# A change to a kernel

A Trainium2 kernel in Tile for eight cores. Each change is traced through the code before it is run; then its result is given, and at the end why.

## The inputs

From the reference program:

~~~python
D_MODEL = 2048
BATCH = 1
SEQ = 256
DEPTH = 2
N_HEADS = 16
HEAD_DIM = 128
N_KV_HEADS = 4
Q_GROUP = N_HEADS // N_KV_HEADS
ATT_WIDTH = N_HEADS * HEAD_DIM
KV_WIDTH = N_KV_HEADS * HEAD_DIM
MOBA_BLOCK = 256
MOBA_TOPK = 3
Q_CHUNK = 128
SWA_WINDOW = 128
SWA_BLOCK = 128
NUM_BUCKETS = 32
MAX_DISTANCE = 128
D_FF = 5504
CONV_WIDTH = 3
N_A_LAYERS = DEPTH // 2
N_B_LAYERS = DEPTH - N_A_LAYERS
ALPHA = (2.0 * DEPTH) ** 0.25
BETA = (8.0 * DEPTH) ** -0.25
LN_EPS = 1e-5
NEG = -1e30
kernel_name = "yoco_moba_swa_convffn_deepnorm"
_drawn_inputs = setup_float32
def setup_float32(seed: int = 0) -> dict:
    key = jax.random.key(0)
    ks = jax.random.split(key, 16)
    f32 = jnp.float32
    nrm = lambda k, shape, s: jax.random.normal(k, shape, f32) * s
    x = nrm(ks[0], (BATCH, SEQ, D_MODEL), 1.0)
    rel_bias = nrm(ks[1], (NUM_BUCKETS, N_HEADS), 0.5)
    qkv_scale = jnp.concatenate([jnp.ones((2 * ATT_WIDTH,), f32), jnp.full((ATT_WIDTH,), BETA, f32)])
    moba_w_qkv = nrm(ks[2], (N_A_LAYERS, D_MODEL, 3 * ATT_WIDTH), D_MODEL ** -0.5) * qkv_scale
    moba_w_o = nrm(ks[3], (N_A_LAYERS, ATT_WIDTH, D_MODEL), BETA * ATT_WIDTH ** -0.5)
    kv_scale = jnp.concatenate([jnp.ones((KV_WIDTH,), f32), jnp.full((KV_WIDTH,), BETA, f32)])
    swa_w_kv = nrm(ks[4], (D_MODEL, 2 * KV_WIDTH), D_MODEL ** -0.5) * kv_scale
    swa_w_q = nrm(ks[5], (N_B_LAYERS, D_MODEL, ATT_WIDTH), D_MODEL ** -0.5)
    swa_sinks = nrm(ks[6], (N_B_LAYERS, N_HEADS), 1.0)
    swa_w_o = nrm(ks[7], (N_B_LAYERS, ATT_WIDTH, D_MODEL), BETA * ATT_WIDTH ** -0.5)
    ffn_w_up = nrm(ks[8], (DEPTH, D_MODEL, 2 * D_FF), D_MODEL ** -0.5)
    ffn_conv_w = nrm(ks[9], (DEPTH, CONV_WIDTH, 2 * D_FF), CONV_WIDTH ** -0.5)
    ffn_conv_b = nrm(ks[10], (DEPTH, 2 * D_FF), 0.01)
    ffn_w_down = nrm(ks[11], (DEPTH, D_FF, D_MODEL), BETA * D_FF ** -0.5)
    ln_g = 1.0 + nrm(ks[12], (DEPTH, 2, D_MODEL), 0.02)
    ln_b = nrm(ks[13], (DEPTH, 2, D_MODEL), 0.02)
    return {"x": x, "rel_bias": rel_bias, "moba_w_qkv": moba_w_qkv, "moba_w_o": moba_w_o,
            "swa_w_kv": swa_w_kv, "swa_w_q": swa_w_q, "swa_sinks": swa_sinks, "swa_w_o": swa_w_o,
            "ffn_w_up": ffn_w_up, "ffn_conv_w": ffn_conv_w, "ffn_conv_b": ffn_conv_b,
            "ffn_w_down": ffn_w_down, "ln_g": ln_g, "ln_b": ln_b}
def setup_float32(seed=0):
    import zlib
    import numpy as np
    out = dict(_drawn_inputs(seed))
    spreads = {}
    factors = {'swa_sinks': 25.728, 'ffn_conv_b': 8.0, 'rel_bias': 2.822, 'swa_w_q': 2.747}
    for name, (base, spread) in spreads.items():
        noise = np.random.default_rng([zlib.crc32(name.encode()), seed]).standard_normal(out[name].shape)
        drawn = base * np.exp(spread * noise) if base else spread * noise
        out[name] = __import__('jax').numpy.asarray(drawn.astype(out[name].dtype))
    for name, factor in factors.items():
        out[name] = (out[name] * factor).astype(out[name].dtype)
    return out
def setup_inputs():
    return {k: jnp.asarray(v).astype(jnp.bfloat16) for k, v in setup_float32(0).items()}
~~~

## The kernel

This version passes the check below. Lines that stand in the diff are not repeated here, as marked.

~~~python
import math
import ml_dtypes
import numpy as np
import concourse.bass as bass
from concourse import mybir
BF = mybir.dt.bfloat16
F32 = mybir.dt.float32
ACT = mybir.ActivationFunctionType
ALU = mybir.AluOpType
AX = mybir.AxisListType
GROUPS = [list(range(8))]
ALL8 = ("core_a", "core_b", "hbm")
D = 2048
KT = 16
HD = 128
DFF = 5504
CH = 688
ALPHA = 4.0 ** 0.25
EPS = 1e-5
# ... lines 20 to 25 stand in the diff
        "moba_w_o": (None, ALL8, None),
        "swa_w_q": (None, None, ALL8),
        "swa_sinks": (None, ALL8),
        "swa_w_o": (None, ALL8, None),
        "ffn_w_down": (None, ALL8, None),
    }
def _bucket(n):
    n = max(n, 0)
    if n < 16:
        return n
    big = 16 + int(np.float32(np.log(np.float32(n) / np.float32(16))) / np.float32(math.log(8.0)) * np.float32(16))
    return min(big, 31)
def _onehot():
    oh = np.zeros((33, 2, NV), np.float32)
    for i in range(NV):
        d = 255 - i
        oh[_bucket(d), :, i] = 1.0
        if d < 0:
            oh[32, :, i] = NEG
        if d >= 128:
            oh[32, 1, i] = NEG
    return oh.astype(ml_dtypes.bfloat16)
def kernel(tc, ins, outs):
    nc = tc.nc
    out = outs[0]
    V, S, T, G = nc.vector, nc.scalar, nc.tensor, nc.gpsimd
    ident_d = nc.inline_tensor(np.eye(128, dtype=np.float32).astype(ml_dtypes.bfloat16), name="ident_d")
# ... lines 53 to 59 stand in the diff
    sel_d = nc.inline_tensor(sel_np.astype(ml_dtypes.bfloat16), name="sel_d")
    oh_d = nc.inline_tensor(_onehot(), name="oh_d")
    skew_d = nc.dram_tensor("skew_d", [128, 4 * NV], BF, kind="Internal")
    with (
        tc.sbuf_pool(name="wt", bufs=1) as wt,
        tc.sbuf_pool(name="cst", bufs=1) as cst,
        tc.sbuf_pool(name="act", bufs=2) as sb,
# ... lines 67 to 83 stand in the diff
            if len(chain) >= dep:
                tc.add_manual_dep(
                    ins_.ins, chain[-dep].ins.name,
                    mybir.DependencyInfo(mybir.DependencyClass.Sync, mybir.DependencyReason.DATA),
# ... lines 88 to 98 stand in the diff
        nc.scalar.dma_start(out=ident[:], in_=ident_d[:])
        oh = scr1[0:33, 3072:3072 + 2 * NV].rearrange("p (a n) -> p a n", a=2)
# ... lines 101 to 107 stand in the diff
        sel = cst.tile([8, 128], BF, name="sel")
        nc.scalar.dma_start(out=sel[:], in_=sel_d[:])
# ... lines 110 to 117 stand in the diff
        wk0 = wt.tile([128, KT, 256], BF, tag="wb", name="wk0")
# ... lines 119 to 132 stand in the diff
        gb = cst.tile([128, 8, 256], BF, name="gb")
        crow = scr1[0:8, 0:2 * CH].rearrange("p (a n) -> p a n", a=2)
        gbrow = scr1[0:8, 4096:6144].rearrange("p (j i f) -> p j i f", j=2, i=4)
        def load_small():
            nc.scalar.dma_start(
                out=crow[0:6, :, :],
                in_=ins["ffn_conv_w"].rearrange("l j (g f) -> (l j) g f", g=2)[:, :, bass.ds(pida * CH, CH)],
            )
            nc.scalar.dma_start(
                out=crow[6:8, :, :],
                in_=ins["ffn_conv_b"].rearrange("l (g f) -> l g f", g=2)[:, :, bass.ds(pida * CH, CH)],
            )
            for j, nm in enumerate(("ln_g", "ln_b")):
                nc.scalar.dma_start(out=gbrow[:, j], in_=ins[nm].rearrange("l i (c f) -> c (l i) f", c=8))
            for hf in range(2):
                nc.scalar.dma_start(
                    out=hres[hf][:],
                    in_=x[0, bass.ds(pida * 16 + hf * 128, 16), :].rearrange("t (c f) -> c t f", c=8),
                )
        def load_up(l):
            g = wt.tile([128, KT, CH], BF, tag=f"ug{l}", name=f"upg{l}")
            v = wt.tile([128, KT, CH], BF, tag=f"uv{l}", name=f"upv{l}")
            src = ins["ffn_w_up"][l].rearrange("(k p) f -> p k f", p=128)
# ... lines 156 to 162 stand in the diff
            b = wt.tile([128, 2, D], BF, tag="uv0" if l else "wc", name=f"dnb{l}")
            src = ins["ffn_w_down"][l]
            for k in range(4):
# ... lines 166 to 172 stand in the diff
        wup[0] = load_up(0)
        wdn[0] = load_down(0)
# ... lines 175 to 195 stand in the diff
        kTs = [cst.tile([128, 2, 256], BF, name="kT0"), cst.tile([128, 1, 256], BF, name="kT1")]
        vts = [cst.tile([128, 2, 256], BF, name="vt0"), cst.tile([128, 2, 128], BF, name="vt1")]
# ... lines 198 to 225 stand in the diff
                for gi in range(2):
                    T.transpose(cps[0:n, 2 * i + gi, :], crow[:, gi, i * 128:i * 128 + n], ident[0:8, 0:8])
            for gi in range(2):
                T.transpose(cps[64 * gi:64 * gi + 64, 10, :], crow[:, gi, 624:688], ident[0:8, 0:8])
# ... lines 230 to 236 stand in the diff
                    S.copy(gb[:, 4 * j + 2 * i:4 * j + 2 * i + 2, :], p_[:].rearrange("p (a f) -> p a f", a=2))
        def src(l, hf, k):
            if l == 0:
                return xT[hf][:, k, :]
            return hT[hf][:, :, k * 16:(k + 1) * 16]
        def ksrc(hf, k):
# ... lines 243 to 273 stand in the diff
                    T.matmul(vp[:], lhsT=src(l, hf, k), rhs=wv0[:, k, :], start=k == 0, stop=k == KT - 1)
                else:
                    T.matmul(vp[:], lhsT=wkv1[:, 1, k, :], rhs=src(l, hf, k), start=k == 0, stop=k == KT - 1)
            if l == 0:
                S.copy(vts[l][:, hf, :], vp[:])
            else:
                vT = sb.tile([128, 128], BF, tag="vT", name="vT")
                S.copy(vT[:], vp[:])
                vT_[hf] = vT
        vT_ = [None, None]
        def g_attn(l, hf, res):
# ... lines 285 to 325 stand in the diff
                    v_ = vts[l][:, b, h * 128:(h + 1) * 128] if l == 0 else vts[l][:, b, :]
                    T.matmul(op[:, h, :], lhsT=v_, rhs=PT[:, h, b, :], start=b == 0, stop=b == nb - 1)
# ... lines 328 to 353 stand in the diff
            t2 = sb.tile([128, 2, 256], BF, tag="t2", bufs=1, name="t2")
            V.tensor_tensor(t2[:], t4[:, 0:2, :], t4[:, 2:4, :], ALU.add)
            red = sb.tile([128, 256], F32, tag="red", bufs=1, name="red")
            V.tensor_tensor(red[:], t2[:, 0, :], t2[:, 1, :], ALU.add)
# ... lines 358 to 403 stand in the diff
            ga = gact[hf]
            wc = lambda s, j, n: scal[0:n, s, 3 * l + j:3 * l + j + 1]
            bc = lambda s, n: scal[0:n, s, 6 + l:7 + l]
            for i in (0, 1, 2, 3, 5, 4):
                n = 112 if i == 4 else 128
                slots = (2 * i, 2 * i + 1) if i < 5 else (10,)
                if hf == 0 and i == 3:
                    assert l == 0 or ("up", 0, 1) in done
                    V.tensor_copy(rm[:, :, 0:64], g[:, :, 624:688])
# ... lines 413 to 419 stand in the diff
                s0, s1 = slots[0], slots[-1] + 1
                if hf == 1:
                    assert ("up", l, 0, i) in done
                    V.tensor_copy(ub[0:n, s0:s1, 0:2], ubuf[0][0:n, s0:s1, 128:130])
                elif l == 1:
                    assert ("up", 0, 1, i) in done
                S.copy(ub[0:n, s0:s1, 2:130], p_[0:n, 0:len(slots), :])
                cv = []
# ... lines 428 to 436 stand in the diff
                    V.tensor_tensor(ga[64:128, 5, :], cv[0][64:128], gl[64:128], ALU.mult)
                else:
                    S.activation(gl[0:n], cv[0][0:n], ACT.Gelu_apprx_tanh)
                    V.tensor_tensor(ga[0:n, i, :], cv[1][0:n], gl[0:n], ALU.mult)
                done.add(("up", l, hf, i))
            done.add(("up", l, hf))
        def g_down(cc, sem, l, hf):
            a, b = wdn[l]
            ga = gact[hf]
# ... lines 446 to 503 stand in the diff
~~~

## The check

Each version is built for the chip and then run in the instruction-level simulator with its race detector on. The run must end, and the outputs must be finite and agree with the reference within bounds. A version can fail by a data race, a semaphore race, a deadlock, NaN or inf, wrong values, a read of memory that it has not written, or a refusal by the build. The simulator fills memory that was never written with NaN and refuses most reads of bytes that still belong to an earlier tile. Tile gives a tile its slot at its first write; tiles of one tag take their slots in the order in which the code first writes them, while other ready work may be reordered; a deadlock over slots is found when the kernel is built.

## Change 1, to the kernel above

~~~diff
--- before.py
+++ after.py
@@ -20,6 +20,7 @@
 NEG = -1e30
 SCALE = HD ** -0.5
 NV = 384
+ORDER = "AASASSAAAAASAABBBABABAAAABBSBBABSSBABBABBBAABAABAABBAAAAAABBBBABBBBABBBAABBBABAABABABAABAABBABAABAAAABBBBABBABABAABABAAAAABAABAABBABBBBBBBABBAABBABBABBBA"
 def input_shard_spec():
     return {
         "rel_bias": (None, ALL8),
@@ -53,7 +54,7 @@
     bind = np.zeros((128, 128), np.float32)
     for p in range(128):
         bind[p, p % 16::16] = 1.0 / D
-    bind_d = nc.inline_tensor(bind, name="bind_d")
+    bind_d = nc.inline_tensor(np.stack([bind, -bind], axis=1), name="bind_d")
     sel_np = np.zeros((8, 128), np.float32)
     for c in range(8):
         sel_np[c, c * 16:c * 16 + 16] = 1.0
@@ -67,17 +68,14 @@
         tc.psum_pool(name="ps", bufs=1) as ps,
     ):
         def up_ps(shape, name, dt=F32):
-            return ps.tile(shape, dt, tag="up", bufs=3, name=name)
+            return ps.tile(shape, dt, tag="up", bufs=2, name=name)
         def dn_ps(shape, name, dt=F32):
-            return ps.tile(shape, dt, tag="dn", bufs=2, name=name)
+            return ps.tile(shape, dt, tag="dn", bufs=3, name=name)
         def at_ps(shape, name, dt=F32):
             return ps.tile(shape, dt, tag="att", bufs=3, name=name)
         pid = nc.sync.partition_id()
         pida = nc.scalar.partition_id()
         chain = []
-        late = []
-        cum = [0.0]
-        eta = {}
         def wload(o, i):
             ins_ = nc.sync.dma_start(out=o, in_=i)
             dep = 5 if len(chain) < 12 else 3
@@ -88,11 +86,6 @@
                     reason="load pacing",
                 )
             chain.append(ins_)
-            n = 2
-            for d_ in o.shape:
-                n *= d_
-            cum[0] += n / 0.32e6
-            return 3.6 + cum[0]
         scr0 = wt.tile([128, KT, CH], BF, tag="ug1", name="scr0")[:].rearrange("p k f -> p (k f)")
         scr1 = wt.tile([128, KT, CH], BF, tag="uv1", name="scr1")[:].rearrange("p k f -> p (k f)")
         ident = cst.tile([128, 128], BF, name="ident")
@@ -101,7 +94,7 @@
         nc.scalar.dma_start(out=oh, in_=oh_d[:])
         rb = cst.tile([33, 2], BF, name="rb")
         nc.scalar.dma_start(out=rb[0:32, :], in_=ins["rel_bias"][:, :])
-        bindt = cst.tile([128, 128], F32, name="bindt")
+        bindt = cst.tile([128, 2, 128], F32, name="bindt")
         nc.scalar.dma_start(out=bindt[:], in_=bind_d[:])
         sink = cst.tile([128, 2], BF, name="sink")
         nc.scalar.dma_start(out=sink[:], in_=ins["swa_sinks"].broadcast_to([128, 2]))
@@ -110,8 +103,8 @@
         x = ins["x"]
         xtok = []
         xa = scr0[:, 0:D]
-        eta["x0a"] = wload(xa[:, 0:1024], x[0, 0:128, 0:1024])
-        eta["x0b"] = wload(xa[:, 1024:2048], x[0, 0:128, 1024:2048])
+        wload(xa[:, 0:1024], x[0, 0:128, 0:1024])
+        wload(xa[:, 1024:2048], x[0, 0:128, 1024:2048])
         xtok.append(xa)
         wqkv = ins["moba_w_qkv"][0].rearrange("(k p) f -> p k f", p=128)
         wq0 = wt.tile([128, KT, 256], BF, tag="wa", name="wq0")
@@ -119,14 +112,14 @@
         wv0 = wt.tile([128, KT, 256], BF, tag="wc", name="wv0")
         for nm, w_, base in (("q0", wq0, 0), ("k0", wk0, 2048), ("v0", wv0, 4096)):
             for k0 in (0, 8):
-                eta[nm] = wload(w_[:, k0:k0 + 8, :], wqkv[:, k0:k0 + 8, bass.ds(pid * 256 + base, 256)])
+                wload(w_[:, k0:k0 + 8, :], wqkv[:, k0:k0 + 8, bass.ds(pid * 256 + base, 256)])
         xb = scr0[:, D:2 * D]
-        eta["x1"] = wload(xb, x[0, 128:256, :])
+        wload(xb, x[0, 128:256, :])
         xtok.append(xb)
         def load_wo(src, tag, name):
             w = wt.tile([128, 2, D], BF, tag=tag, name=name)
             for h in range(2):
-                eta[name] = wload(w[:, h, :], src[0, h * 128:(h + 1) * 128, :])
+                wload(w[:, h, :], src[0, h * 128:(h + 1) * 128, :])
             return w
         wo0 = load_wo(ins["moba_w_o"], "wo0", "wo0")
         hres = [cst.tile([128, 256], BF, name=f"xres{hf}") for hf in range(2)]
@@ -156,7 +149,7 @@
             for c0, cn, ks in ((0, 256, 8), (256, 432, 4)):
                 for w_, base in ((g, 0), (v, DFF)):
                     for k0 in range(0, KT, ks):
-                        eta[f"u{l}_{c0}"] = wload(w_[:, k0:k0 + ks, c0:c0 + cn], src[:, k0:k0 + ks, bass.ds(pid * CH + base + c0, cn)])
+                        wload(w_[:, k0:k0 + ks, c0:c0 + cn], src[:, k0:k0 + ks, bass.ds(pid * CH + base + c0, cn)])
             return g, v, wt.tile([128, KT, 128], BF, tag="wr", name=f"rem{l}")
         def load_down(l):
             a = wt.tile([128, 4, D], BF, tag="ug0" if l else "dn0a", name=f"dna{l}")
@@ -166,7 +159,7 @@
                 wload(a[:, k, :], src[k * 128:(k + 1) * 128, :])
             wload(b[0:112, 0, :], src[512:624, :])
             nc.gpsimd.memset(b[0:64, 1, :], 0.0)
-            eta[f"d{l}"] = wload(b[64:128, 1, :], src[624:688, :])
+            wload(b[64:128, 1, :], src[624:688, :])
             return a, b
         wup = [None, None]
         wdn = [None, None]
@@ -175,21 +168,22 @@
         wq1 = wt.tile([128, KT, 256], BF, tag="wa", name="wq1")
         sq = ins["swa_w_q"][0].rearrange("(k p) f -> p k f", p=128)
         for k0 in (0, 8):
-            eta["q1"] = wload(wq1[:, k0:k0 + 8, :], sq[:, k0:k0 + 8, :])
+            wload(wq1[:, k0:k0 + 8, :], sq[:, k0:k0 + 8, :])
         wkv1 = wt.tile([128, 2, KT, HD], BF, tag="wb", name="wkv1")
         skv = ins["swa_w_kv"].rearrange("(k p) f -> p k f", p=128)
         kvh = pid // 2
         for j in range(2):
             for k0 in (0, 8):
-                eta["kv1"] = wload(wkv1[:, j, k0:k0 + 8, :], skv[:, k0:k0 + 8, bass.ds(kvh * HD + j * 512, HD)])
+                wload(wkv1[:, j, k0:k0 + 8, :], skv[:, k0:k0 + 8, bass.ds(kvh * HD + j * 512, HD)])
         wo1 = load_wo(ins["swa_w_o"], "wo0", "wo1")
         wup[1] = load_up(1)
         wdn[1] = load_down(1)
+        mhalf = cst.tile([128, 1], F32, name="mhalf")
+        epsv = cst.tile([128, 1], F32, name="epsv")
         rbx = cst.tile([33, 2, 128], BF, name="rbx")
         vrep = scr1[:, 1536:1536 + 4 * NV].rearrange("p (a n) -> p a n", a=4)
         biast = cst.tile([128, 4, 256], BF, name="biast")
         scal = cst.tile([128, 11, 8], F32, name="scal")
-        mhalf = cst.tile([128, 1], F32, name="mhalf")
         recv = [cst.tile([128, 8, 256], BF, name=f"recv{h}") for h in range(2)]
         hT = [cst.tile([128, 8, 256], BF, name=f"hT{h}") for h in range(2)]
         qTs = [cst.tile([128, 2, 128], BF, name=f"qT{h}") for h in range(2)]
@@ -198,28 +192,28 @@
         ubuf = [cst.tile([128, 11, 130], BF, name=f"ub{h}") for h in range(2)]
         gact = [cst.tile([128, 6, 128], BF, name=f"ga{h}") for h in range(2)]
         xT = [scr0[:, (2 + h) * D:(3 + h) * D].rearrange("p (k t) -> p k t", k=KT) for h in range(2)]
-        U = 0.064
         def g_setup():
-            yield 0, 0, 0
+            yield "s_init"
             V.memset(rb[32:33, :], 1.0)
             V.memset(mhalf[:], -0.5)
+            V.memset(epsv[:], EPS * D / 8)
             V.memset(ubuf[0][:, :, 0:2], 0.0)
             for h in range(2):
                 G.memset(gact[h][:], 0.0)
             V.tensor_copy(rbx[:], rb[:].unsqueeze(2).broadcast_to([33, 2, 128]))
-            yield 0, 1.2, 4.5
+            yield "s_vps"
             for l in range(2):
                 for h in range(2):
                     p_ = at_ps([128, NV], "vps")
                     T.matmul(p_[:], lhsT=rbx[:, h, :], rhs=oh[:, l, :], start=True, stop=True)
                     V.tensor_copy(vrep[:, 2 * l + h, :], p_[:])
-            yield 0.3, 0, 0
+            yield "s_skew"
             nc.scalar.dma_start(out=skew_d[:, :], in_=vrep.rearrange("p a b -> p (a b)"))
             load_small()
-            yield 4.5, 0, 0
+            yield "s_bias"
             ap = bass.AP(skew_d[:, :].tensor, 127, [[4 * NV - 1, 128], [NV, 4], [1, 256]])
             nc.scalar.dma_start(out=biast[:], in_=ap)
-            yield 0, 1.0, 16.0
+            yield "s_cps"
             cps = at_ps([128, 11, 8], "cps", BF)
             for i in range(5):
                 n = 112 if i == 4 else 128
@@ -230,7 +224,7 @@
             for s0, s1, n in ((0, 8, 128), (8, 10, 112), (10, 11, 128)):
                 V.tensor_copy(scal[0:n, s0:s1, :], cps[0:n, s0:s1, :])
             for j in range(2):
-                yield 0, 0.9, 17.0
+                yield "s_gps"
                 for i in range(2):
                     p_ = at_ps([128, 512], "gps")
                     T.matmul(p_[:], lhsT=sel[:], rhs=gbrow[:, j, 2 * i:2 * i + 2, :].rearrange("p a f -> p (a f)"), start=True, stop=True)
@@ -243,31 +237,33 @@
             return hT[hf][:, :, k * 16:(k + 1) * 16]
         done = set()
         def g_xT(hf):
-            for b in range(2):
-                yield 0, 8 * U, eta["x0a" if b == 0 else "x0b"] if hf == 0 else eta["x1"]
-                p_ = up_ps([128, 8, 128], "xtp", BF)
-                for j in range(8):
-                    k = b * 8 + j
+            for b in range(4):
+                yield "xT"
+                p_ = dn_ps([128, 4, 128], "xtp", BF)
+                for j in range(4):
+                    k = b * 4 + j
                     T.transpose(p_[:, j, :], xtok[hf][:, k * 128:(k + 1) * 128], ident[:])
-                V.tensor_copy(xT[hf][:, b * 8:b * 8 + 4, :], p_[:, 0:4, :])
-                S.copy(xT[hf][:, b * 8 + 4:b * 8 + 8, :], p_[:, 4:8, :])
+                if b % 2 == 0:
+                    V.tensor_copy(xT[hf][:, b * 4:b * 4 + 4, :], p_[:])
+                else:
+                    S.copy(xT[hf][:, b * 4:b * 4 + 4, :], p_[:])
         def g_proj(l, hf):
             wq = wq0 if l == 0 else wq1
             nk = 2 if l == 0 else 1
             qp = at_ps([128, 2, 128], "qp")
             for h in range(2):
-                yield 0, 16 * U, eta[f"q{l}"]
+                yield "q"
                 for k in range(KT):
                     T.matmul(qp[:, h, :], lhsT=wq[:, k, h * 128:(h + 1) * 128], rhs=src(l, hf, k), start=k == 0, stop=k == KT - 1)
             S.copy(qTs[hf][:], qp[:])
             kp = at_ps([128, nk, 128], "kp")
             for h in range(nk):
-                yield 0, 16 * U, eta["k0" if l == 0 else "kv1"]
+                yield "k"
                 for k in range(KT):
                     w_ = wk0[:, k, h * 128:(h + 1) * 128] if l == 0 else wkv1[:, 0, k, :]
                     T.matmul(kp[:, h, :], lhsT=w_, rhs=src(l, hf, k), start=k == 0, stop=k == KT - 1)
             V.tensor_copy(kTs[l][:, :, hf * 128:(hf + 1) * 128], kp[:])
-            yield 0, 16 * nk * U, eta["v0" if l == 0 else "kv1"]
+            yield "v"
             vp = at_ps([128, nk * 128], "vp")
             for k in range(KT):
                 if l == 0:
@@ -285,41 +281,43 @@
             nb = hf + 1
             nk = nb * 128
             ext = l
+            yield "sp"
             if hf:
                 assert ("v", l, 0) in done
-            yield 0, 0.1 * nb, 0
             sp = at_ps([128, 2, nk], "sp")
             for h in range(2):
                 T.matmul(sp[:, h, :], lhsT=qTs[hf][:, h, :], rhs=kTs[l][:, h if l == 0 else 0, 0:nk], start=True, stop=True)
             L = sb.tile([128, 2, 257], F32, tag="L", bufs=1, name="L")
-            V.scalar_tensor_tensor(L[:, :, 0:nk], sp[:], SCALE, biast[:, 2 * l:2 * l + 2, 256 - nk:256], ALU.mult, ALU.add)
+            nmx = sb.tile([128, 2], F32, tag="nmx", name="nmx")
+            P = sb.tile([128, 2, 257], BF, tag="P", name="P")
+            sm = sb.tile([128, 2], F32, tag="sm", name="sm")
+            rs = sb.tile([128, 2], F32, tag="rs", name="rs")
+            P2 = sb.tile([128, 2, 256], BF, tag="P2", name="P2")
             if ext:
                 V.tensor_copy(L[:, :, nk:nk + 1], sink[:].unsqueeze(2))
-            nmx = sb.tile([128, 2], F32, tag="nmx", name="nmx")
-            V.tensor_reduce(nmx[:], L[:, :, 0:nk + ext], AX.X, ALU.max, negate=True)
-            P = sb.tile([128, 2, 257], BF, tag="P", name="P")
-            sm = sb.tile([128, 2], F32, tag="sm", name="sm")
+            for h in range(2):
+                V.scalar_tensor_tensor(L[:, h, 0:nk], sp[:, h, :], SCALE, biast[:, 2 * l + h, 256 - nk:256], ALU.mult, ALU.add)
+            for h in range(2):
+                V.tensor_reduce(nmx[:, h:h + 1], L[:, h, 0:nk + ext], AX.X, ALU.max, negate=True)
             for h in range(2):
                 S.activation(P[:, h, 0:nk + ext], L[:, h, 0:nk + ext], ACT.Exp, bias=nmx[:, h:h + 1], accum_out=sm[:, h:h + 1])
-            rs = sb.tile([128, 2], F32, tag="rs", name="rs")
-            V.reciprocal(rs[:], sm[:])
-            P2 = sb.tile([128, 2, 256], BF, tag="P2", name="P2")
-            for h in range(2):
+            for h in range(2):
+                V.reciprocal(rs[:, h:h + 1], sm[:, h:h + 1])
                 V.tensor_scalar(P2[:, h, 0:nk], P[:, h, 0:nk], rs[:, h:h + 1], None, ALU.mult)
             if l == 1:
-                yield 0.3, 0.06, 0
+                yield "vtp"
                 vtp = at_ps([128, 128], "vtp", BF)
                 T.transpose(vtp[:], vT_[hf][:], ident[:])
                 V.tensor_copy(vts[l][:, hf, :], vtp[:])
             done.add(("v", l, hf))
-            yield 2.3 + 0.4 * nb, 0.1 * nb, 0
+            yield "tp"
             tp = at_ps([128, 2, nb, 128], "tp", BF)
             for h in range(2):
                 for b in range(nb):
                     T.transpose(tp[:, h, b, :], P2[:, h, b * 128:(b + 1) * 128], ident[:])
             PT = sb.tile([128, 2, 2, 128], BF, tag="PT", name="PT")
             V.tensor_copy(PT[:, :, 0:nb, :], tp[:])
-            yield 0.6, 0.1 * nb, 0
+            yield "op"
             op = at_ps([128, 2, 128], "op")
             for h in range(2):
                 for b in range(nb):
@@ -328,26 +326,28 @@
             oT = sb.tile([128, 2, 128], BF, tag="oT", name="oT")
             S.copy(oT[:], op[:])
             res.append(oT)
-        def g_contract(cc, sem, hf, lhs, rhs, ks, e, w0):
+        def g_contract(cc, sem, hf, lhs, rhs, ks, label):
             part = sb.tile([128, D], BF, tag="big", name="part")
             inc = 0
-            for n in range(4):
-                yield w0 if n == 0 else 0, 4 * len(ks) * U, e
-                p_ = dn_ps([128, 512], "dnp")
+            for n in range(8):
+                if n % 2 == 0:
+                    yield label
+                p_ = dn_ps([128, 256], "dnp")
                 for k in ks:
                     T.matmul(p_[:], lhsT=lhs(k), rhs=rhs(k, n), start=k == ks[0], stop=k == ks[-1])
-                b0 = n * 512
-                S.copy(part[:, b0:b0 + 256], p_[:, 0:256])
-                V.tensor_copy(part[:, b0 + 256:b0 + 512], p_[:, 256:512])
-                if n % 2:
-                    c = n // 2
+                if n % 2 == 0:
+                    V.tensor_copy(part[:, n * 256:(n + 1) * 256], p_[:])
+                else:
+                    S.copy(part[:, n * 256:(n + 1) * 256], p_[:])
+                if n % 4 == 3:
+                    c = n // 4
                     inc += cc.remote_dma_broadcast_einops(
                         recv[hf][64 * c:64 * c + 64], part[:, c * 1024:(c + 1) * 1024], remote_sem=sem,
                         rearrange="R (S t) (c f) -> S (c t) R f", sizes=dict(c=4),
                     )
             cc.wait_inc(sem, inc, acquire=[recv[hf][:]])
         def g_norm(cc, sem, hf, ln, last):
-            yield 3.6, 0, 0
+            yield "red"
             rv = recv[hf]
             t4 = sb.tile([128, 4, 256], BF, tag="t4", bufs=1, name="t4")
             V.tensor_tensor(t4[:], rv[:, 0:4, :], rv[:, 4:8, :], ALU.add)
@@ -358,46 +358,45 @@
             y = sb.tile([128, 256], F32, tag="y", name="y")
             st = sb.tile([128, 2], F32, tag="st", name="st")
             V.scalar_tensor_tensor(y[:], hres[hf][:], ALPHA, red[:], ALU.mult, ALU.add, accum_out=st[:, 0:1])
-            sqj = sb.tile([128, 256], BF, tag="sqj", bufs=1, name="sqj")
-            S.activation(sqj[:], y[:], ACT.Square, accum_out=st[:, 1:2])
-            yield 2.4, 0.1, 0
-            mp = at_ps([128, 2], "mp")
-            T.matmul(mp[:], lhsT=bindt[:], rhs=st[:], start=True, stop=True)
-            mv = sb.tile([128, 4], F32, tag="mv", name="mv")
-            V.tensor_copy(mv[:, 0:2], mp[:])
-            V.tensor_tensor(mv[:, 2:3], mv[:, 0:1], mv[:, 0:1], ALU.mult)
-            V.scalar_tensor_tensor(mv[:, 3:4], mv[:, 1:2], EPS, mv[:, 2:3], ALU.add, ALU.subtract)
+            S.activation(t2[:, 0, :], y[:], ACT.Square, accum_out=st[:, 1:2])
+            yield "mp"
+            mp = at_ps([128, 3], "mp")
+            T.matmul(mp[:, 0:1], lhsT=bindt[:, 0, :], rhs=st[:, 0:1], start=True, stop=True)
+            T.matmul(mp[:, 2:3], lhsT=bindt[:, 1, :], rhs=st[:, 0:1], start=True, stop=True)
+            T.matmul(mp[:, 1:2], lhsT=bindt[:, 0, :], rhs=st[:, 1:2], start=True, stop=False)
+            T.matmul(mp[:, 1:2], lhsT=bindt[:, 0, :], rhs=epsv[:], start=False, stop=True)
+            var = sb.tile([128, 1], F32, tag="var", name="var")
+            V.tensor_scalar(var[:], mp[:, 0:1], mp[:, 2:3], mp[:, 1:2], ALU.mult, ALU.add)
             rstd = sb.tile([128, 1], F32, tag="rstd", name="rstd")
-            G.tensor_tensor(rstd[:], mv[:, 3:4], mhalf[:], ALU.pow)
+            G.tensor_tensor(rstd[:], var[:], mhalf[:], ALU.pow)
             z = sb.tile([128, 256], F32, tag="z", name="z")
-            V.scalar_tensor_tensor(z[:], y[:], mv[:, 0:1], gb[:, ln, :], ALU.subtract, ALU.mult)
+            V.scalar_tensor_tensor(z[:], y[:], mp[:, 0:1], gb[:, ln, :], ALU.subtract, ALU.mult)
             hb = sb.tile([128, 256], BF, tag="hb", name="hb")
             V.scalar_tensor_tensor(hb[:], z[:], rstd[:], gb[:, 4 + ln, :], ALU.mult, ALU.add)
             if last:
                 inc = cc.remote_dma_broadcast_einops(hT[hf][:], hb[:], remote_sem=sem, repeat="R p f -> S p R f")
                 cc.wait_inc(sem, inc, acquire=[hT[hf][:]])
-                yield 4.5, 0, 0
+                yield "out"
                 for c in range(8):
                     (nc.sync if c % 2 else nc.scalar).dma_start(
                         out=out[0, hf * 128:(hf + 1) * 128, c * 256:(c + 1) * 256].rearrange("(r t) f -> t r f", t=16),
                         in_=hT[hf][16 * c:16 * c + 16],
                     )
                 return
-            yield 1.9, 0.15, 0
+            yield "ltp"
             tp = at_ps([128, 2, 128], "ltp", BF)
             for j in range(2):
                 T.transpose(tp[:, j, :], hb[:, j * 128:(j + 1) * 128], ident[:])
             snd = sb.tile([128, 256], BF, tag="snd", name="snd")
             sv = snd[:].rearrange("p (c j t) -> p j c t", c=8, j=2)
             tv = tp[:].rearrange("p j (c t) -> p j c t", c=8)
-            V.tensor_copy(sv[:, 0], tv[:, 0])
-            S.copy(sv[:, 1], tv[:, 1])
+            V.tensor_copy(sv, tv)
             inc = cc.remote_dma_broadcast_einops(hT[hf][:], snd[:], remote_sem=sem, repeat="R p f -> S p R f")
             cc.wait_inc(sem, inc, acquire=[hT[hf][:]])
+            yield "hres"
             hf32 = sb.tile([128, 256], F32, tag=f"hr{hf}", bufs=1, name="hf32")
             V.scalar_tensor_tensor(hf32[:], z[:], rstd[:], gb[:, 4 + ln, :], ALU.mult, ALU.add)
             hres[hf] = hf32
-            yield 3.0, 0, 0
         def g_up(l, hf):
             g, v, rm = wup[l]
             ub = ubuf[hf]
@@ -413,7 +412,7 @@
                     V.tensor_copy(rm[:, :, 64:128], v[:, :, 624:688])
                 p_ = up_ps([128, 2, 128], "upp")
                 for j, s in enumerate(slots):
-                    yield 0, 16 * U, eta[f"u{l}_0"] if i < 2 else eta[f"u{l}_256"] + (0.7 if i == 5 else 0)
+                    yield f"u{i}"
                     for k in range(KT):
                         lh = rm[:, k, :] if i == 5 else (g, v)[j][:, k, i * 128:i * 128 + n]
                         T.matmul(p_[0:n, j, :], lhsT=lh, rhs=ksrc(hf, k), start=k == 0, stop=k == KT - 1)
@@ -428,9 +427,10 @@
                 for j, s in enumerate(slots):
                     t = sb.tile([128, 128], BF, tag=f"cv{j}", name="cv")
                     S.activation(t[0:n], p_[0:n, j, :], ACT.Identity, scale=wc(s, 2, n), bias=bc(s, n))
-                    V.scalar_tensor_tensor(t[0:n], ub[0:n, s, 1:129], wc(s, 1, n), t[0:n], ALU.mult, ALU.add)
-                    V.scalar_tensor_tensor(t[0:n], ub[0:n, s, 0:128], wc(s, 0, n), t[0:n], ALU.mult, ALU.add)
                     cv.append(t)
+                for d in (1, 0):
+                    for j, s in enumerate(slots):
+                        V.scalar_tensor_tensor(cv[j][0:n], ub[0:n, s, d:d + 128], wc(s, d, n), cv[j][0:n], ALU.mult, ALU.add)
                 gl = sb.tile([128, 128], BF, tag="gl", name="gl")
                 if i == 5:
                     S.activation(gl[64:128], cv[0][0:64], ACT.Gelu_apprx_tanh)
@@ -446,58 +446,33 @@
             def lhs(k):
                 return ga[0:112, 4, :] if k == 4 else ga[:, k, :]
             def rhs(k, n):
-                c = slice(n * 512, (n + 1) * 512)
+                c = slice(n * 256, (n + 1) * 256)
                 if k < 4:
                     return a[:, k, c]
                 return b[0:112, 0, c] if k == 4 else b[:, 1, c]
-            yield from g_contract(cc, sem, hf, lhs, rhs, (0, 1, 2, 3, 5, 4), eta[f"d{l}"], 1.5)
+            yield from g_contract(cc, sem, hf, lhs, rhs, (0, 1, 2, 3, 5, 4), "d")
         def g_wo(cc, sem, l, hf, oT):
             w = wo0 if l == 0 else wo1
-            yield from g_contract(cc, sem, hf, lambda k: oT[:, k, :], lambda k, n: w[:, k, n * 512:(n + 1) * 512], (0, 1), eta[f"wo{l}"], 0.6)
-        prio = [3, 1, 9]
+            yield from g_contract(cc, sem, hf, lambda k: oT[:, k, :], lambda k, n: w[:, k, n * 256:(n + 1) * 256], (0, 1), "w")
         def g_stream(cc, hf, sems):
             yield from g_xT(hf)
             for l in range(2):
-                prio[hf] = 5 - hf
                 yield from g_proj(l, hf)
                 res = []
                 yield from g_attn(l, hf, res)
                 yield from g_wo(cc, next(sems), l, hf, res[0])
-                prio[hf] = 7 - hf
                 yield from g_norm(cc, next(sems), hf, 2 * l, False)
-                prio[hf] = 1 - hf
                 yield from g_up(l, hf)
-                prio[hf] = 3 - hf
                 yield from g_down(cc, next(sems), l, hf)
-                prio[hf] = 7 - hf
                 yield from g_norm(cc, next(sems), hf, 2 * l + 1, l == 1)
-        def merge(gens):
-            pe = 0.0
-            pend = []
-            for i, g_ in enumerate(gens):
-                pend.append([i, 0.0, next(g_)])
-            while pend:
-                best = None
-                for p_ in pend:
-                    i, end, (w_, d_, m_) = p_
-                    rdy = max(end + w_, m_)
-                    st_ = max(rdy, pe) if d_ else rdy
-                    key = (max(st_, pe) if st_ <= pe else st_, -prio[i])
-                    if best is None or key < best[0]:
-                        best = (key, p_, st_)
-                _, p_, st_ = best
-                d_ = p_[2][1]
-                if d_:
-                    pe = st_ + d_
-                p_[1] = st_ + d_
-                try:
-                    p_[2] = next(gens[p_[0]])
-                except StopIteration:
-                    pend.remove(p_)
         with tc.collective(
             replica_groups=GROUPS, shared_outs=[t[:] for t in (*recv, *hT)], sems=16
         ) as cc:
             sl = list(cc.sems)
             E_ = mybir.EngineType
             with tc.manual_schedule(engines={E_.PE, E_.Activation, E_.DVE, E_.Pool}):
-                merge([g_stream(cc, 0, iter(sl[:8])), g_stream(cc, 1, iter(sl[8:])), g_setup()])
+                gens = [g_stream(cc, 0, iter(sl[:8])), g_stream(cc, 1, iter(sl[8:])), g_setup()]
+                for g_ in gens:
+                    next(g_)
+                for ch in ORDER:
+                    next(gens["ABS".index(ch)], None)
~~~

### Trace

1. Hunks in order.
- `ORDER` is added: one letter per generator step.
- `bind_d` and `bindt` become [128, 2, 128], holding bind and -bind.
- PSUM tag "up" goes from 3 to 2 bufs, "dn" from 2 to 3; "att" stays at 3.
- The `eta`, `cum` and `late` bookkeeping leaves `wload` and the loads.
- `epsv` is added and `mhalf` is declared earlier.
- `g_setup` and all other yields become labels.
- `g_xT` takes four steps in "dn" tiles.
- `g_attn` splits its work per head and writes the sink first.
- `g_contract` works in 256-column pieces.
- `g_norm` gets a new variance, square scratch in `t2`, and one evacuation of `tp`; `hres` moves behind a yield.
- `g_up` reorders the conv taps.
- `merge` is replaced by one `next` per generator and one `next` per letter of `ORDER`.

2. PSUM space. "up" 2 + "dn" 3 + "att" 3 = 8 tiles. The largest are `[128, 512]` F32 and `[128, 2, 256]` F32 at 2 KiB, and `cps` is 176 bytes per partition. The Trainium skill on PSUM gives 8 banks of 2 KiB, so they fit. SBUF gains 512 bytes for the second half of `bindt` and loses `sqj`'s 512; the rest is small.

3. Could slots deadlock under the new buf counts? `p_` of `upp` stays open across the two `yield f"u{i}"` steps of one stream. Two streams hold at most two, and "up" has two. `xtp` and `dnp` are written and drained inside one step. In "att", only `qp` and `kp` span yields, at most one per stream, so the third slot remains for the tiles opened and drained within a step. No cycle is seen.

4. Variance. `bind[p, p % 16::16] = 1.0 / D`, so each output row sums 8 partitions. `epsv` holds EPS * D / 8, and its matmul gives 8 * (EPS * D / 8) / D = EPS. Column 0 is the mean, column 2 is minus the mean, and column 1 is E[y²] + EPS. `V.tensor_scalar(var[:], mp[:, 0:1], mp[:, 2:3], mp[:, 1:2], ALU.mult, ALU.add)` therefore gives E[y²] + EPS - mean². That is right.

5. Is the accumulation into column 1 safe? Column 0, column 2 and the first matmul of column 1 each start a group, clearing the bank's bits but not its data. The `epsv` matmul with `start=False` comes directly after the column 1 start, so only that column needs its bit set, and it is. The Trainium skill on PSUM says matmuls land in issue order. Columns 0 and 2 keep their data.

6. Operand legality. The variance instruction has one PSUM tensor input and two PSUM pointer scalars. The skill's PSUM page allows one tensor input and does not count pointer scalars; both scalars are F32. `z` takes `y` from SBUF and `mp[:, 0:1]` as a scalar. GpSimd's `pow` reads `var` and `mhalf`, both in SBUF. All are legal.

7. Attention. `L[:, :, nk:nk + 1]` is written from `sink`, then `L[:, h, 0:nk]` for both heads, before `tensor_reduce` reads `0:nk + ext`. With l=0, ext=0 and the sink column is not read. `rs[:, h:h + 1]` is written before its head's `P2`. No column is read unwritten.

8. Contraction. n runs 0 to 7 with 256 columns each. Sends occur at n=3 (c=0, columns 0:1024) and n=7 (c=1, columns 1024:2048). Both `rhs` slices use 256 as well. The geometry matches the old 512 version.

9. Setup against consumers. `s_bias` is the fourth S, after the eighth A; A's `sp` is its tenth step, so `biast` is coded first. The second `s_gps` is the seventh S, after A's step 17 ("red") and before step 18 ("mp"), which reads `gb`. The seventh S ends setup, which has 7 yields.

10. How many `next` calls does a stream need? `g_xT` yields 4. Layer 0: `g_proj` 2+2+1 = 5, `g_attn` 3 (sp, tp, op), `g_wo` 4, `g_norm` 4 (red, mp, ltp, hres), `g_up` 11 (five pairs and slot 10 alone), `g_down` 4, `g_norm` 4: 35. Layer 1: 4 + 4 (vtp added) + 4 + 4 + 11 + 4 + 3 (red, mp, out) = 34. The total is 4 + 35 + 34 = 73. The first `next(g_)` reaches yield 1, so 73 letters are needed to run the code after yield 73, "out". The left-out lines are unchanged, and every yield printed changed form, so no further yield is counted.

11. Counting `ORDER` in tens:
AASASSAAAA ASAABBBABA BAAAABBSBB ABSSBABBAB BBAABAABAA BBAAAAAABB BBABBBBABB BAABBBABAA BABABAABAA BBABAABAAA ABBBBABBAB ABAABABAAA ABAABAABBA BBBBBBBABB AABBABBABB BA.
That is 152 letters, while 73 + 73 + 7 = 153. A per group: 7, 5, 4, 3, 6, 6, 2, 5, 6, 6, 3, 7, 6, 1, 4, 1 = 72. B: 0, 4, 5, 5, 4, 4, 8, 5, 4, 4, 7, 3, 4, 9, 6, 1 = 73. S: 3 + 1 + 1 + 2 = 7.

12. Does the disagreement resolve through a shorter A stream? `hf` alters no yield: `g_up` and `g_norm` yield alike for both halves, and `nb` does not enter a yield count. Milestones: A's run of six letters ends at 31, the last `u` step of layer 0, and a run of four covers 48 to 51, the layer 1 `w` steps. The count of 73 stands for both streams.

13. Consequence. A's 72nd letter runs the code after yield 72 ("mp"): matmuls, `hb`, the broadcast into `hT[0]`, `cc.wait_inc`, then it stops at `yield "out"`. The `dma_start` loop for `out[0, 0:128, ...]` is never reached. No code drains the generators after `for ch in ORDER`. B has 73 letters and writes rows 128 to 255.

14. Do the builder asserts trip earlier? B's layer 1 `sp` is its step 44, coded after A's step 44. B's layer 1 `u0` is finished at step 57, when A has run 65. A's layer 1 `u` begins at 56, well after B's layer 0 `u` ended at 31. They hold.

15. Forecast. Arithmetic, banks and asserts close. The ranking fault is the missing 73rd step of stream A: rows 0 to 127 of the output are never stored, on every schedule. Unwritten memory is filled with NaN, so the output would not be finite. The residual doubt is the hand count of a 152-letter string.

Verdict before the run: it produces NaN or inf (chance of passing: 36 in 100).

### Result

The version passed the check.

## Why change 1 passed

A near version deadlocked:

~~~text
concourse.bass_interp.DeadlockException: Deadlock detected!
Tile upv1_177 (needed by I-180, InstDMACopy from kernel.py::80) is waiting for a slot of tag 'uv1' of pool 'wt' (bufs=1); all of that tag's slots are held by scr1_111.
If the tiles on a line above must be live at the same time, raise bufs= for their tag or give some of them another tag.
~~~

From that version to this one:

~~~diff
--- before.py
+++ after.py
@@ -21,5 +21,5 @@
 SCALE = HD ** -0.5
 NV = 384
-ORDER = "AASAASAAAAAABBBBAABAAAABBBBASBBABBBABABBAABAAABABAAAAABBBBSBBBBBABABAABBBABAABSABABBAAAABABBAABAAAABBBBSABBABAABABAABAAAABAABAABBBBBBBABBBBAAABBABBABSBBA"
+ORDER = "AASASSAAAAASAABBBABABAAAABBSBBABSSBABBABBBAABAABAABBAAAAAABBBBABBBBABBBAABBBABAABABABAABAABBABAABAAAABBBBABBABABAABABAAAAABAABAABBABBBBBBBABBAABBABBABBBA"
 def input_shard_spec():
     return {
@@ -367,5 +367,5 @@
             T.matmul(mp[:, 1:2], lhsT=bindt[:, 0, :], rhs=epsv[:], start=False, stop=True)
             var = sb.tile([128, 1], F32, tag="var", name="var")
-            V.scalar_tensor_tensor(var[:], mp[:, 0:1], mp[:, 2:3], mp[:, 1:2], ALU.mult, ALU.add)
+            V.tensor_scalar(var[:], mp[:, 0:1], mp[:, 2:3], mp[:, 1:2], ALU.mult, ALU.add)
             rstd = sb.tile([128, 1], F32, tag="rstd", name="rstd")
             G.tensor_tensor(rstd[:], var[:], mhalf[:], ALU.pow)
~~~

The riskiest place is the new `ORDER`, which fixes the engines' instruction order under `tc.manual_schedule`. `scr1` and `upv1` share tag `uv1` with one slot, as the message says, so `load_up(1)` cannot write `upv1` until `scr1`'s last reader is done. That reader is the second `s_gps` step, whose matmul takes `gbrow`, a slice of `scr1`.

Here the seventh S is the 34th of 153 letters. Stream A has then run 17 steps ("red" of layer 0) and B 10. Layer 1's up matmuls begin at step 56 of either stream, and the first to read `upv1` is in step 57. The last reader of `scr1` therefore precedes them on TensorE, and the slot can be freed.

In the near version the last S is the fourth letter from the end, after the layer 1 up steps of both streams. TensorE would wait there for `upv1`, its load for the slot, and the slot for a matmul queued behind on TensorE. The message names `upv1_177` waiting and `scr1_111` holding; the TensorE link is inferred from the code. The other line that differs, `V.tensor_scalar` for `V.scalar_tensor_tensor`, bears on the value of `var` and touches no tile of tag `uv1`.

The string also holds 73 A, 73 B and 7 S, exactly what the generators need after the first `next`. So `for ch in ORDER` runs everything, both "out" steps included. The pass shows nothing about the chip.

The trace in hindsight. Step 11 went wrong. It split the string as "ABAABABAAA ABAABAABBA", but the printed text has five A in a row there: `BABAAAAABAABAABB`. The right split is ABAABABAAA AABAABAABB ABBBBBBBAB BAABBABBAB BBA, which gives 153 letters with 73 A. One letter was lost, and step 13's missing "out" step and step 15's forecast rest on it. The expected total of 153, which step 11 formed from step 10's counts, differed by exactly one; step 12 checked only milestones up to A's step 51, before the lost letter, so it could not expose the slip. Recopying the tail would have.

No step asked whether `scr1` is released before layer 1 needs `uv1`; step 3 covered PSUM tags only. Step 9 did place the seventh S correctly, though only to protect `gb`.

Step 14 is loose: `done.add(("v", l, hf))` runs in A's step 45, not 44, and A has run 66 steps, not 65, at B's step 57. Both asserts still hold.

To carry over. When a hand-written order string replaces a scheduler, recount its letters from the source after any off-by-one, and check that the last reader of each tile sharing a one-slot tag is issued before the first instruction that needs the tag's next tile.
